# A change to a kernel

A Trainium2 kernel in raw Bass. Each change is traced through the code before it is run; then its result is given, and at the end why.

## The inputs

From the reference program:

~~~python
D_MODEL = 2048
BATCH = 1
SEQ = 256
DEPTH = 2
CHUNK = 64
N_MIXERS = 3
EPS = 1e-6
DA_HEAD_DIM = 128
DA_HEADS = D_MODEL // (2 * DA_HEAD_DIM)
DA_VALUE_DIM = 2 * DA_HEAD_DIM
Q_BLOCK = 128
S5_GROUP = 16
S5_GROUPS = D_MODEL // S5_GROUP
S5_STATE = 64
S5_DT_MIN = 0.001
S5_DT_MAX = 0.1
RET_QK_DIM = 256
RET_HEADS = D_MODEL // RET_QK_DIM
RET_V_DIM = 2 * RET_QK_DIM
ROPE_BASE = 10000.0
D_FF = 4 * D_MODEL
N_A = (DEPTH + N_MIXERS - 1) // N_MIXERS
N_B = (DEPTH + N_MIXERS - 2) // N_MIXERS
N_C = DEPTH // N_MIXERS
F32 = jnp.float32
DEPTH_2 = 1
FOX_HEAD_DIM = 128
FOX_WIDTH = D_MODEL // 2
FOX_HEADS = FOX_WIDTH // FOX_HEAD_DIM
RWKV_HEAD_DIM = 64
RWKV_WIDTH = D_MODEL // 2
RWKV_HEADS = RWKV_WIDTH // RWKV_HEAD_DIM
DECAY_LORA = max(32, int(round(D_MODEL ** 0.5 * 1.8 / 32)) * 32)
AAA_LORA = max(32, int(round(D_MODEL ** 0.5 * 1.8 / 32)) * 32)
RMS_EPS = 1e-6
GN_EPS = 64e-5
L2_EPS = 1e-12
FOX_COLS = sum(FOX_SIZES)
RWKV_COLS = sum(RWKV_SIZES)
def setup_inputs(seed=0):
    out = dict(first_inputs(seed))
    for name, value in second_inputs(seed + 1).items():
        if name != "x":
            out[name + "_2"] = value
    return out
def setup_inputs(seed=0):
    import zlib
    import numpy as np
    out = dict(_drawn_inputs(seed))
    spreads = {}
    factors = {'a_subln': 3.411,
     'b_a_re': 64.0,
     'b_a_im': 30.12,
     'b_log_dt': 36.576,
     'b_b_re': 41.192,
     'b_b_im': 44.288,
     'b_c_re': 42.984,
     'b_c_im': 45.912,
     'fox_forget_bias_2': 21.92,
     'rwkv_w2_2': 4.965,
     'rwkv_a0_2': 5.784,
     'rwkv_r_k_2': 3.746,
     'rwkv_ln_w_2': 4.389,
     'rwkv_ln_b_2': 8.0}
    for name, (base, spread) in spreads.items():
        noise = np.random.default_rng([zlib.crc32(name.encode()), seed]).standard_normal(out[name].shape)
        drawn = base * np.exp(spread * noise) if base else spread * noise
        out[name] = __import__('jax').numpy.asarray(drawn.astype(out[name].dtype))
    for name, factor in factors.items():
        out[name] = (out[name] * factor).astype(out[name].dtype)
    return out
~~~

## The kernel

This version passes the check below. Parts that the changes do not touch are left out, as marked.

~~~python
import math
from contextlib import ExitStack
import concourse.bass as bass
from concourse import mybir
F32 = mybir.dt.float32
F32R = mybir.dt.float32r
ALU = mybir.AluOpType
ACT = mybir.ActivationFunctionType
AX = mybir.AxisListType.X
P = 128
S = 256
MT = S // P
D = 2048
KT = D // P
NW = 512
# ... lines 16 to 32 left out
H1 = D // 2
# ... lines 34 to 37 left out
R_HD = 64
R_HEADS = H1 // R_HD
R_PAIRS = R_HEADS // 2
# ... lines 41 to 45 left out
TC = 64
LEVELS = 5
# ... lines 48 to 62 left out
S5_HP = S5_PAIRS // 2
S5_BASE = S5_STEPS + 6
S5_HIGH = 72 + 1
S5_TURNED = S5_HIGH + 54
S5_CHOSEN = S5_TURNED + 7
# ... lines 68 to 74 stand in the diff
        self.value = {name: i + 1 for i, name in enumerate(names)}
        assert len(self.value) == len(names)
        self.passed = 0
    def __getitem__(self, name):
        return self.value[name]
    def mark(self, sem, ins, *name):
        self.passed += 1
        assert self.value[name] == self.passed, (name, self.passed, self.value[name])
        ins.then_inc(sem, 1)
# ... lines 84 to 112 left out
def fox_steps():
# ... lines 114 to 117 left out
        sums, turns, probs, scores = n >= 3, 2 <= n <= F_ITEMS + 1, 1 <= n <= F_ITEMS, n < F_ITEMS
        pe += [("fv", n - 3)] * sums + [("ft", n - 2)] * turns + [("fs", n)] * scores
        act += [("fv", n - 3)] * sums + [("ft", n - 2)] * turns + [("fe", n)] * scores
        dve += [("fr", n - 1), ("fp", n - 1)] * probs
        dve += ([("fc", n)] * (n % 2) + [("fm", n), ("fx", n), ("fn", n)]) * scores
    act += [("sz", 0), ("sz", 1)]
# ... lines 124 to 129 stand in the diff
        pe += [("lin", m), ("cum", m), ("tot", m)] + [("T", m, i) for i in range(8)]
        act += [("decay",)] * (m == 0) + [("sqrt", m), ("sigw", m), ("sgH", m), ("siga", m)]
        act += [("sz", i) for i in range(MT)] * (m == 0)
        act += [("E2", m), ("E1", m), ("E0", m), ("E3", m), ("lam", m)] + [("T", m, i) for i in range(8)]
        dve += [("kk0", m), ("kk2", m), ("kks", m), ("kkm", m), ("kkr", m), ("kk", m), ("sgL", m)]
        dve += [("ka", m), ("k'", m), ("b", m), ("sum", m, 0), ("sum", m, 1), ("bo0", m), ("bo1", m), ("bon", m)]
        dve += [("kkh", m), ("rh", m), ("bh", m), ("kh", m), ("bt", m), ("kt", m)]
        dve += [("zz", i) for i in range(MT)] * (m == 0)
    ends = [[("mu", m), ("nm", m), ("yc", m), ("y2", m), ("vs", m), ("bv", m), ("sr", m), ("yn", m), ("yw", m),
             ("yb", m), ("yv", m), ("ob", m)] for m in range(MT)]
    for m in range(MT):
# ... lines 141 to 152 stand in the diff
        act += [(name, m, q) for name in "UW" for q in range(2)] + [("sd", 0)] * m
        act += [(name, m, q) for name in "MY" for q in range(2)]
        dve += [("R", m, c) for c in range(2)]
        for c in range(2):
            dve += [("sl", m, c), ("sn", m, c), ("S", m, c)]
# ... lines 158 to 177 left out
        self.chunk = 0
# ... lines 179 to 188 left out
def build(nc, I, out):
    with ExitStack() as ctx:
# ... lines 191 to 199 left out
        def at(region, offset_kib, name, shape, dt=F32):
            base, size = regions[region]
            nbytes = 4 * math.prod(shape[1:])
            assert offset_kib * 1024 + nbytes <= size, (name, offset_kib, nbytes, size)
            return nc.alloc_sbuf_tensor_at(name, shape, dt, offset=base + int(offset_kib * 1024))
        X = sb("X", [P, MT, D])
# ... lines 206 to 211 left out
        stg = at("stg", 0, "stgs", [P, 2, MT, NW])
# ... lines 213 to 283 left out
        rr = at("hid", 0, "rr", [P, MT, H1])
        kr = at("hid", 8, "kr", [P, MT, H1])
        vr = at("hid", 16, "vr", [P, MT, H1])
        zb = at("hid", 24, "zb", [P, MT, H1])
        kkrT = [at("mix", 16 * m, f"kkrT{m}", [P, R_PAIRS, 2, P]) for m in range(MT)]
# ... lines 289 to 294 left out
        sg = [at("mix", 16 * m + 8, f"sg{m}", [P, H1]) for m in range(MT)]
        sa = [at("mix", 16 * m + 12, f"sa{m}", [P, H1]) for m in range(MT)]
        zs = at("mix", 24, "zs", [P, MT, H1])
        kkh = [at("mix", 32, "kkh0", [P, H1]), at("hid", 0, "kkh1", [P, H1])]
        bt = [at("mix", 36, "bt0", [P, H1]), at("gain", 4, "bt1", [P, H1])]
# ... lines 300 to 310 stand in the diff
        yy = [at("hid", 4, "yy0", [P, H1]), at("mix", 32, "yy1", [P, H1])]
        y2 = at("mix", 36, "y2", [P, H1])
        lnw = at("mix", 8, "lnw", [P, H1])
        lnb = at("mix", 12, "lnb", [P, H1])
        prev = at("gain", 0, "prev", [P, MT, NW])
# ... lines 316 to 323 left out
        rsm = sb("rsm", [P, 10, R_HEADS])
# ... lines 325 to 328 left out
        eye64 = sb("eye64", [P, TC])
# ... lines 330 to 335 left out
        level = sb("level", [P, LEVELS + 2, P])
# ... lines 337 to 344 left out
        RPE, RACT, RDVE = Steps(rpe_names), Steps(ract_names), Steps(rdve_names)
        srs = sb("srs", [P, 3, S5_PAIRS])
        g_dram = nc.dram_tensor("g_scratch", (P, S5_L, S5_C, 2, S5_P), F32, kind="Internal").ap()
        f_dram = nc.dram_tensor("f_scratch", (2, P, S5_HP, 2, S5_L * S5_C), F32, kind="Internal").ap()
        k_dram = nc.dram_tensor("k_scratch", (2, 8, P, S5_L * S5_C), F32, kind="Internal").ap()
        r_dram = nc.dram_tensor("r_scratch", (P, S5_PAIRS, 2, S5_N), F32, kind="Internal").ap()
# ... lines 351 to 376 left out
        acc = [[ctx.enter_context(nc.psum_tensor(f"acc{a}{m}", [P, NW], F32)) for m in range(MT)] for a in range(2)]
        tp = [ctx.enter_context(nc.psum_tensor(f"tp{b}", [P, 2, S], F32)) for b in range(2)]
        wk = [ctx.enter_context(nc.psum_tensor(f"wk{b}", [P, 2, S], F32)) for b in range(2)]
# ... lines 380 to 446 left out
        r_pe, r_act, r_dve = sem("r_pe"), sem("r_act"), sem("r_dve")
# ... lines 448 to 458 left out
        def _(sp):
            t = Tally()
            def load(c, j, src):
                sp.wait_ge(split_done, c * UNITS + (j + 1))
                sp.dma_start(raw[:, j % RAW], src).then_inc(raw_in[j % RAW], 16)
# ... lines 464 to 483 left out
            def load_g(b):
                n = b % 3
                src = g_dram.rearrange("(h q e g) s c r p -> h (g s c) q e (r p)", h=2, e=2, g=2)
                for h in range(2):
                    sp.dma_start(gt[:, n, 2 * h:2 * h + 2].rearrange("p e r s -> p e (r s)"), src[h, :, b]).then_inc(gt_in[n], 16)
            def load_r(b):
                n = b % 4
                src = r_dram.rearrange("p (h q e) c s -> p h q (e c s)", h=2, e=2)[:, :, b]
                sp.dma_start(rt[:, n].rearrange("p (h e) c s -> p h (e c s)", h=2), src).then_inc(rt_in[n], 16)
            def load_f(b):
                n = b % 3
                src = f_dram.rearrange("h p (q e) r s -> p h q (e r s)", e=2)[:, :, b]
                sp.dma_start(ft[:, n].rearrange("p (h e) r s -> p h (e r s)", h=2), src).then_inc(ft_in[n], 16)
# ... lines 497 to 521 left out
            for q in range(QT):
                cols = slice(q * NW, (q + 1) * NW)
                sp.dma_start(X[:, :, cols], I["x"][0].rearrange("(m p) n -> p m n", p=P)[:, :, cols]).then_inc(x_in[q], 16)
                if q:
                    sp.dma_start(gain[:, cols], I["norm_mix"][0:1, cols].broadcast_to([P, NW])).then_inc(gain_first[q], 16)
# ... lines 527 to 575 left out
        def _(pool):
# ... lines 577 to 587 left out
            def second_layer_masks():
                mk = [0]
                def mlink(ins):
                    mk[0] += 1
                    ins.then_inc(mask_step, 1)
                    pool.wait_ge(mask_step, mk[0])
                def keep(t, pattern, base, mult, fill=0.0, op=ALU.is_ge):
                    mlink(nc.gpsimd.affine_select(out=t, in_=t, compare_op=op, fill=fill, base=base,
                                                  pattern=pattern, channel_multiplier=mult))
                def blocks(t, v):
                    mlink(nc.gpsimd.memset(t, 0.0))
                    for g in range(2):
                        h = slice(64 * g, 64 * g + 64)
                        mlink(nc.gpsimd.memset(t[h, h], v))
                mlink(nc.gpsimd.memset(cmask[:], 0.0))
                keep(cmask[:], [[-1, P]], 0, 1, NEG)
                mlink(nc.gpsimd.memset(tri[:], 1.0))
                keep(tri[:], [[1, P]], 0, -1)
                mlink(nc.gpsimd.memset(eye64[:], 0.0))
                keep(eye64[:], [[-1, TC]], 0, 1, 1.0, ALU.not_equal)
                keep(eye64[:], [[-1, TC]], -TC, 1, 1.0, ALU.not_equal)
                for e in range(2):
                    blocks(mask2[:, e], 1.0)
                    keep(mask2[:, e], [[1, P]], e - 1, -1)
                for e, by in enumerate((1, -1)):
                    blocks(decay[:, e], 1.0)
                    keep(decay[:, e], [[by, P]], -1, -by)
                mlink(nc.gpsimd.memset(tot[:], 0.0))
                for g in range(2):
                    mlink(nc.gpsimd.memset(tot[64 * g:64 * g + 64, g:g + 1], NEG_DECAY))
                mlink(nc.gpsimd.memset(shift[:], 0.0))
                keep(shift[:], [[1, P]], -1, -1, 1.0, ALU.not_equal)
                keep(shift[:], [[1, P]], 0, -1, -1.0, ALU.not_equal)
                mlink(nc.gpsimd.memset(corner[:], 0.0))
                keep(corner[:], [[-P, P]], -(P - 1), 1, 1.0, ALU.not_equal)
# ... lines 623 to 635 stand in the diff
                assert mk[0] == MASK_STEPS, mk[0]
            def s5_tables():
                n = [0]
                def link(ins):
                    n[0] += 1
# ... lines 641 to 656 left out
                ar, ai = sv[:, 19].unsqueeze(1).broadcast_to(wide), sv[:, 12].unsqueeze(1).broadcast_to(wide)
                def times_a(dst, src):
                    for r in range(2):
                        for i in range(4):
                            c = slice(4 * i, 4 * i + 4)
                            link(nc.gpsimd.tensor_tensor(sb_t2[:, c], ar, src[:, c, r], ALU.mult))
# ... lines 663 to 697 left out
                for a in range(2):
                    for lvl in range(3):
# ... lines 700 to 702 left out
                        by = [e0[:, c].unsqueeze(1).unsqueeze(3).broadcast_to(sh) for c in range(2)]
# ... lines 704 to 737 left out
                for i in range(S5_PAIRS // 8):
# ... lines 739 to 751 left out
                    src = k_dram.rearrange("h q (a g c) n -> g c (h q a) n", a=4, g=2)[g][:, :, 0:(S5_L - e) * S5_C]
                    pool.dma_start(Tt[rows, :, e * S5_C:], src).then_inc(toep_in, 16)
                    if i == 5:
                        pool.dma_start(gain[:], norms[2].broadcast_to([P, D])).then_inc(gain_in, 16)
# ... lines 756 to 779 left out
            def previous_tokens():
                for n in range(8):
# ... lines 782 to 784 left out
                    pool.dma_start(prev[1:P], stg[0:P - 1, par]).then_inc(prev_in, 16)
                    pool.dma_start(prev[0:1, 1], stg[P - 1:P, par, 0]).then_inc(prev_in, 16)
                    if n:
                        pool.dma_start(mixmu[:], I["rwkv_shift_mix_2"][:, n * NW:(n + 1) * NW].broadcast_to([P, NW])).then_inc(mixmu_in, 16)
            def delta_parameters():
                def bcast(name, dst, s):
                    pool.dma_start(dst, I[name].broadcast_to([P, H1])).then_inc(s, 16)
# ... lines 792 to 799 left out
                for m in range(MT):
# ... lines 801 to 806 left out
                    pool.dma_start(par[:], I["rwkv_r_k_2"].rearrange("o h n -> o (h n)").broadcast_to([P, H1])).then_inc(r_par_in, 16)
                pool.wait_ge(r_pe, RPE["L", 0])
                bcast("rwkv_ln_w_2", lnw[:], r_ln_in)
                bcast("rwkv_ln_b_2", lnb[:], r_ln_in)
            for n, g in enumerate(norms):
# ... lines 812 to 817 left out
                if n and n != 2:
                    pool.dma_start(gain[:], g.broadcast_to([P, D])).then_inc(gain_in, 16)
                if n == 4:
                    pool.dma_start(gain2[:], I["norm_gain_2"][0:1].broadcast_to([P, D])).then_inc(gain_in, 16)
# ... lines 822 to 829 left out
        def _(pe):
# ... lines 831 to 1159 left out
            pe.wait_ge(mask_step, MASK_STEPS)
# ... lines 1161 to 1241 left out
            C = [tp[0], tp[1], wk[0], wk[1]]
            C = [b[:].rearrange("p a s -> p (a s)") for b in C]
            B = [acc[0][0], acc[0][1], acc[1][0], acc[1][1]]
            B = [b[:] for b in B] + C
            def wait(name_act=None, name_dve=None):
                if name_act:
                    pe.wait_ge(r_act, RACT[name_act])
                if name_dve:
                    pe.wait_ge(r_dve, RDVE[name_dve])
            def prep_lin(m):
                pe.wait_ge(r_low_in[m], 64)
                wait(name_dve=("one",))
                if m:
                    wait(("T", m - 1, 7))
# ... lines 1256 to 1262 left out
            def prep_cum(m):
                wait(name_dve=("sgL", m))
                wait(("siga", m))
# ... lines 1266 to 1272 left out
            def prep_tot(m):
                wait(("E3", m))
# ... lines 1275 to 1277 left out
            def prep_turn(m, part):
                wait(("T", m, 3) if part else ("E3", m))
                pairs = ((kkh[m][:], "kkh"), (rr[:, m], "rh")) if part else ((E1[m][:], "bh"), (E2[m][:], "kh"))
                for i, (src, name) in enumerate(pairs):
                    wait(name_dve=(name, m))
                    for q in range(2):
                        if not part and i and q:
                            wait(("lam", m))
# ... lines 1286 to 1306 left out
            def turn_half(src, parts=range(4)):
                for g in parts:
                    turn(t.group + g, [(src[:, m, (2 * g + k) * P:(2 * g + k + 1) * P], tp[g % 2][:, k, m * P:m * P + P])
                                       for k in range(2) for m in range(MT)])
            pe.wait_ge(r_act, RACT["T", 1, 7])
            pe.wait_ge(f_dve, FDVE["og", 1])
            turn_half(fo, range(2))
            pe.wait_ge(acc_free, 2 * t.fill + 4)
            half = [slice(0, TC), slice(TC, P)]
            quads = [(a, b) for a in range(2) for b in range(2)]
# ... lines 1317 to 1322 stand in the diff
                        if j == 2:
                            wait(("Y", m - 1, 1))
                        wait(name_dve=("O", m - 1, 1) if j == 3 else ("S", m - 1, 1))
                    elif j == 2:
                        turn_half(fo, range(2, 4))
                    elif j == 3:
                        pe.wait_ge(group_free, t.group + 6)
                    b0 = (0, 2, 6, 4)[j]
                    for pp in range(2):
                        for v in range(2):
                            for e, c in quads:
                                p = 2 * j + pp
                                o = B[b0 + e][half[c], (2 * pp + v) * P:(2 * pp + v + 1) * P]
                                last = nc.tensor.matmul(o, bkT[m][half[e], p, v, half[c]], kkrT[m][half[e], p, :, half[c]],
                                                        start=True, stop=True)
                    RPE.mark(r_pe, last, "A", m, j)
                wait(name_dve=("A", m, 0, 1))
                for p in range(R_PAIRS):
                    for e, c in quads:
                        last = nc.tensor.matmul(B[e][half[c], p * TC:(p + 1) * TC], kkrT[m][half[e], p, 0, half[c]],
                                                bkT[m][half[e], p, 0, half[c]], start=True, stop=True)
                RPE.mark(r_pe, last, "L", m)
                wait(name_dve=("A", m, 3, 1))
                for h in range(R_HEADS):
                    for c in range(2):
# ... lines 1348 to 1390 stand in the diff
                for p in range(R_PAIRS):
                    for c, e in quads:
                        cols = slice(p * P + 64 * e, p * P + 64 * e + 64)
                        nc.tensor.matmul(B[2 + c][half[e], p * TC:(p + 1) * TC], kr[half[c], m, cols], vr[half[c], m, cols],
                                         start=True, stop=False)
                    for c, e in quads:
                        cols = slice(p * P + 64 * e, p * P + 64 * e + 64)
                        last = nc.tensor.matmul(B[2 + c][half[e], p * TC:(p + 1) * TC], bt[m][half[c], cols], nW[half[c], cols],
                                                start=False, stop=True)
                RPE.mark(r_pe, last, "N", m)
                for h in heads:
                    cols = slice((nat(h) % 8) * TC, (nat(h) % 8 + 1) * TC)
                    for c in range(2):
                        nc.tensor.matmul(B[6 + nat(h) // 8][half[c], cols], A4[h // 8][half[c], h % 8, 1], nW[half[c], head(h)],
                                         start=True, stop=False)
                    for c in range(2):
                        last = nc.tensor.matmul(B[6 + nat(h) // 8][half[c], cols], A4[h // 8][half[c], h % 8, 3], vr[half[c], m, head(h)],
                                                start=False, stop=True)
                RPE.mark(r_pe, last, "Y", m)
                for c in range(2):
                    if c == 0:
                        wait(("M", m, 1))
                        if m:
                            wait(name_dve=("S", m - 1, 1))
                    else:
                        wait(name_dve=("S", m, 0))
# ... lines 1417 to 1421 left out
                    wait(name_dve=("R", m, 1))
# ... lines 1423 to 1500 left out
        def _(act):
            t = Tally()
            def split(c, half, small=False, units=None):
                for j in units or range(half * HALF, half * HALF + HALF):
                    loads = j // RAW + 1
                    act.wait_ge(raw_in[j % RAW], c * (16 * UNITS // RAW) + (16 * loads * (2 if small else 1) + t.extra))
                    act.wait_ge(unit_used, c * UNITS + (j + 1))
                    n = LC if small else NW
                    nc.scalar.copy(wH[:, j % SPLIT, :, 0:n], raw[:, j % RAW, :, 0:n]).then_inc(high_done, 1)
# ... lines 1510 to 1553 left out
            def high(n, nh, bank, dst):
                act.wait_ge(group_done, n + 1)
                nc.scalar.copy(dst, tp[bank][:]).then_inc(group_high, 1)
# ... lines 1557 to 1600 left out
            def mlp(after=None, ready=added, tail=False):
                lead_ends(ready)
                c0, f0, g0, q0 = t.chunk, t.fill, t.group, t.square
                def block_of(b, after=None, entry=False, tail=False):
# ... lines 1605 to 1607 left out
                    for c in range(8):
# ... lines 1609 to 1617 left out
                        if c < 4:
# ... lines 1619 to 1621 left out
                            for m in range(MT):
                                nc.scalar.activation(stg[:, c % 2, m], acc[c % 2][m][:], ACT.Relu).then_inc(relu_done, 1)
# ... lines 1624 to 1642 left out
            act.dma_start(lamv[:], I["a_lambda"].rearrange("o a d -> o (a d)").broadcast_to([P, 4 * DA_HD])).then_inc(lam_in, 16)
            act.dma_start(subg[:], I["a_subln"].broadcast_to([P, DA_VD])).then_inc(lam_in, 16)
# ... lines 1645 to 1661 left out
            def qk_turned(w, kind):
                for g in range(2):
# ... lines 1664 to 1666 left out
                    nc.scalar.copy(dst[:, k:k + 2], tp[g][:]).then_inc(group_free, 1)
# ... lines 1668 to 1686 left out
            def turned_probs(i):
# ... lines 1688 to 1691 left out
                nc.scalar.copy(pT[:, i % 2].rearrange("p k q -> p (k q)")[:, 0:nk], tp[i % 2][:, 0, 0:nk]).then_inc(group_free, 1)
# ... lines 1693 to 1771 left out
            nc.scalar.copy(rs4, tp[0][:, 0, 0:S5_L]).then_inc(rs_in, 1)
# ... lines 1773 to 1842 left out
            def gate(c):
# ... lines 1844 to 1848 left out
                for m in range(MT):
                    bank = acc[0][m][:] if c else tp[m][:].rearrange("p a s -> p (a s)")
                    nc.scalar.activation(stg[:, (c // 2) % 2, m], bank, ACT.Sigmoid).then_inc(acc_free, 1)
# ... lines 1852 to 1862 left out
            act.dma_start(mixmu[:], I["rwkv_shift_mix_2"][:, 0:NW].broadcast_to([P, NW])).then_inc(f_in, 16)
            act.dma_start(lmu[:], I["rwkv_shift_mix_2"][:, 4 * H1:].broadcast_to([P, 2 * LORA])).then_inc(f_in, 16)
            act.dma_start(fbias[:], I["fox_forget_bias_2"].broadcast_to([P, F_HEADS])).then_inc(f_in, 16)
# ... lines 1866 to 1880 left out
            def second_turned(c):
                if c < 4:
                    for g in range(2):
# ... lines 1884 to 1886 left out
                        nc.scalar.copy(dst[:, k:k + 2], tp[g][:]).then_inc(group_free, 1)
# ... lines 1888 to 1891 left out
            def second_out(c):
# ... lines 1893 to 1895 left out
                for m in range(MT):
                    r = rboth[:, m:m + 1]
                    src = acc[c % 2][m][:]
# ... lines 1899 to 1913 left out
                    elif c > 16:
                        nc.scalar.activation(dst, src, ACT.Sigmoid, scale=r).then_inc(acc_free, 1)
                    else:
                        nc.scalar.activation(dst, src, ACT.Copy, scale=r).then_inc(acc_free, 1)
                if c > 16:
                    n = c - 17
                    act.wait_ge(acc_free, 2 * (f0 + 16 + n) + 6)
                    act.dma_start(gates[n // 4][:, :, (n % 4) * NW:(n % 4 + 1) * NW], stg[:, c % 2]).then_inc(gate_out[c % 2], 16)
# ... lines 1922 to 1952 left out
            C = [tp[0], tp[1], wk[0], wk[1]]
            C = [b[:].rearrange("p a s -> p (a s)") for b in C]
            B = [acc[0][0], acc[0][1], acc[1][0], acc[1][1]]
            B = [b[:] for b in B] + C
# ... lines 1957 to 1960 left out
            def prep_slot(p):
# ... lines 1962 to 1970 left out
                if s == 1:
                    act.wait_ge(r_dve, RDVE["kks", m])
                    RACT.mark(r_act, nc.scalar.activation(rsm[:, 1], rsm[:, 0], ACT.Sqrt), "sqrt", m)
                    act.wait_ge(r_pe, RPE["lin", m])
# ... lines 1975 to 1978 left out
                    act.wait_ge(r_act, RACT["sigw", m])
# ... lines 1980 to 1982 left out
                if s == 3:
                    act.wait_ge(r_dve, RDVE["sum", m, 1])
                    RACT.mark(r_act, nc.scalar.activation(E2[m][:], E1[m][:], ACT.Exp, scale=-NEG_DECAY), "E2", m)
                    RACT.mark(r_act, nc.scalar.activation(E1[m][:], E1[m][:], ACT.Exp, scale=NEG_DECAY), "E1", m)
                    act.wait_ge(r_dve, RDVE["bon", m])
                    factor("E0", bt[m], 0, m)
                    factor("E3", par, 2, m)
                if s == 6:
                    act.wait_ge(r_pe, RPE["tot", m])
                    RACT.mark(r_act, nc.scalar.activation(lamT[:, m].rearrange("p a c -> p (a c)"), C[3][:, 0:2 * R_PAIRS], ACT.Exp), "lam", m)
                if s in (7, 9):
                    if s == 7:
                        act.wait_ge(r_dve, RDVE["bt", m])
                    for i in range(2 * s - 14, 2 * s - 10):
                        dst = (bkT if i < 4 else kkrT)[m][:, 4 * (i % 2):4 * (i % 2) + 4, (i // 2) % 2]
                        act.wait_ge(r_pe, RPE["T", m, i])
                        RACT.mark(r_act, nc.scalar.copy(dst, C[i % 4].rearrange("p (a t) -> p a t", a=4)), "T", m, i)
# ... lines 2000 to 2006 left out
            def end(m):
                act.wait_ge(r_dve, RDVE["vs", m])
                RACT.mark(r_act, nc.scalar.activation(rsm[:, 5], rsm[:, 4], ACT.Sqrt, bias=gn_eps, scale=1.0 / R_HD), "sd", m)
            for m in range(MT):
# ... lines 2011 to 2017 stand in the diff
                if m:
                    end(m - 1)
                act.wait_ge(r_pe, RPE["M", m])
                for c in range(2):
                    RACT.mark(r_act, nc.scalar.copy(MM[:, c].rearrange("p a s -> p (a s)"), B[c]), "M", m, c)
                act.wait_ge(r_pe, RPE["Y", m])
                for q in range(2):
                    RACT.mark(r_act, nc.scalar.copy(yy[m][:, q * NW:(q + 1) * NW], B[6 + q]), "Y", m, q)
# ... lines 2026 to 2035 left out
            split(t.chunk, 1, units=(4,))
            end(MT - 1)
            split(t.chunk, 1, units=(5, 6))
            high_half(8)
            split(t.chunk, 1, units=(7,))
# ... lines 2041 to 2074 left out
        def _(dve):
            t = Tally()
            def split(c, half, small=False, units=None):
                for j in units or range(half * HALF, half * HALF + HALF):
                    dve.wait_ge(high_done, c * UNITS + (j + 1))
                    n = LC if small else NW
                    nc.vector.tensor_tensor(wL[:, j % SPLIT, :, 0:n], raw[:, j % RAW, :, 0:n],
                                            wH[:, j % SPLIT, :, 0:n].bitcast(F32), ALU.subtract).then_inc(split_done, 1)
# ... lines 2083 to 2095 left out
            def head_chunks(slot, last):
                for k in range(12):
                    c = t.chunk + k
                    split(c, 1, units=(4, 5))
                    slot(k, 0)
                    split(c, 1, units=(6, 7))
# ... lines 2102 to 2109 stand in the diff
                    split(t.chunk, 1, units=(4 + i,))
                last(4)
            def slot_chunks(slot, evac):
                for k in range(8):
                    c = t.chunk + k
                    split(c, 1, units=(4, 5, 6))
                    slot(3 * k)
                    split(c, 1, units=(7,))
                    split(c + 1, 0, units=(0, 1))
                    slot(3 * k + 1)
                    split(c + 1, 0, units=(2, 3))
# ... lines 2121 to 2125 left out
            def low(nh, bank, dH, dL):
                dve.wait_ge(group_high, nh + 1)
                nc.vector.tensor_tensor(dL, tp[bank][:], dH.bitcast(F32), ALU.subtract).then_inc(group_free, 1)
# ... lines 2129 to 2140 left out
            def lead_gain(q, g=gain, fill=None, glu=None):
                cols = slice(q * NW, (q + 1) * NW)
                for m in range(MT):
# ... lines 2144 to 2147 left out
                    nc.vector.tensor_tensor(xn[:, m, cols], X[:, m, cols], g[:, cols], ALU.mult).then_inc(xn_done, 1)
# ... lines 2149 to 2180 left out
            def add_to_x(c, par, cols):
                done(c)
                for m in range(MT):
                    nc.vector.tensor_tensor(X[:, m, cols], X[:, m, cols], acc[par][m][:], ALU.add).then_inc(acc_free, 1)
# ... lines 2185 to 2251 left out
            lv = lamv[:].rearrange("p (a b) d -> p a b d", b=2)
            nc.vector.tensor_tensor(lamp[:], lv[:, :, 0], lv[:, :, 1], ALU.mult).then_inc(lam_step, 1)
# ... lines 2254 to 2258 left out
            def first_root(i):
# ... lines 2260 to 2263 left out
                if i == 3:
                    dve.wait_ge(lam_exp, 1)
                    nc.vector.tensor_tensor(nlam, lame[:, 1:2], lame[:, 0:1], ALU.subtract).then_inc(lam_step, 1)
# ... lines 2267 to 2269 left out
            def own(*name):
                dve.wait_ge(d_dve, DDVE[name])
# ... lines 2272 to 2404 left out
            def phases():
                dve.wait_ge(s5_turn, 1)
                for g in range(2):
                    half = slice(64 * g, 64 * g + 64)
                    src = wk[0][half].rearrange("p a s -> p (a s)")[:, 0:3 * P].rearrange("p (v s g) -> p v s g", v=3, g=2)
                    nc.vector.tensor_copy(srs[half], src[:, :, :, g]).then_inc(s5_back, 1)
            def turned_matrices(b, dst, sign):
                for g in range(2):
                    half = slice(64 * g, 64 * g + 64)
                    src = wk[b % 2][half].rearrange("p a s -> p (a s)").rearrange("p (s g c) -> p s g c", g=2, c=S5_C)
# ... lines 2415 to 2447 left out
            def kernels(h):
# ... lines 2449 to 2453 left out
                src = wk[h][:].rearrange("p a s -> p (a s)").rearrange("p (q n) -> p q n", q=8)
# ... lines 2455 to 2536 left out
            for k in range(S5_B + 5):
# ... lines 2538 to 2542 left out
                if k >= 6 and k % 2 == 0:
# ... lines 2544 to 2546 left out
                    nc.vector.tensor_tensor(tokens(hL), acc[1][1][:].rearrange("p (k s n) -> p k s n", k=2, s=S5_L),
                                            tokens(hH).bitcast(F32), ALU.subtract).then_inc(group_free, 1)
# ... lines 2549 to 2558 left out
            def glu(c):
# ... lines 2560 to 2562 left out
                for m in range(MT):
# ... lines 2564 to 2568 left out
                    nc.vector.tensor_tensor(X[:, m, cols], X[:, m, cols], g, ALU.add).then_inc(glu_added, 1)
# ... lines 2570 to 2578 left out
            dve.wait_ge(mask_step, MASK_STEPS)
# ... lines 2580 to 2619 left out
            def shift_mix(n):
# ... lines 2621 to 2627 left out
                nc.vector.tensor_tensor(o, prev[:], stg[:, c % 2], ALU.subtract).then_inc(shift_mul, 1)
# ... lines 2629 to 2633 left out
                nc.vector.tensor_tensor(o, o, stg[:, c % 2], ALU.add).then_inc(shift_out, 2)
# ... lines 2635 to 2678 left out
            C = [tp[0], tp[1], wk[0], wk[1]]
            C = [b[:].rearrange("p a s -> p (a s)") for b in C]
            B = [acc[0][0], acc[0][1], acc[1][0], acc[1][1]]
            B = [b[:] for b in B] + C
            hd = lambda t: t.rearrange("p (h n) -> p h n", n=R_HD)
            wide = lambda t: t.unsqueeze(2).broadcast_to([P, R_HEADS, R_HD])
            over = lambda t: t.unsqueeze(1).broadcast_to([P, 8, TC])
            eight = lambda b: b.rearrange("p (a t) -> p a t", a=8)
            TT = nc.vector.tensor_tensor
            def step(ins, *name):
                RDVE.mark(r_dve, ins, *name)
            def own(*name):
                dve.wait_ge(r_dve, RDVE[name])
            def normed_keys(m):
                if m:
                    dve.wait_ge(r_pe, RPE["T", m - 1, 7])
# ... lines 2695 to 2701 left out
            def keys_scaled(m):
                kk = kkh[m]
                dve.wait_ge(r_act, RACT["sqrt", m])
# ... lines 2705 to 2709 left out
                dve.wait_ge(r_act, RACT["sgH", m])
                step(TT(sgL[m][:], sg[m][:], sgH[m][:].bitcast(F32), ALU.subtract), "sgL", m)
            def keys_mixed(m):
                dve.wait_ge(r_act, RACT["siga", m])
# ... lines 2714 to 2719 left out
            def running(m):
                dve.wait_ge(r_pe, RPE["cum", m])
# ... lines 2722 to 2732 left out
            def decayed(m):
                dve.wait_ge(r_act, RACT["E3", m])
# ... lines 2735 to 2738 left out
            def prep_slot(p):
# ... lines 2740 to 2742 left out
                if p == 10:
                    for i in range(MT):
                        dve.wait_ge(r_act, RACT["sz", i])
# ... lines 2746 to 2790 left out
            def end_gated(m):
# ... lines 2792 to 2794 left out
                dve.wait_ge(r_act, RACT["sd", m])
                step(nc.vector.reciprocal(rsm[:, 7], rsm[:, 5]), "sr", m)
                own("sr", m)
                step(TT(hd(y[:]), hd(y[:]), wide(rsm[:, 7]), ALU.mult), "yn", m)
                dve.wait_ge(r_ln_in, 32)
                own("yn", m)
                step(TT(y[:], y[:], lnw[:], ALU.mult), "yw", m)
                own("yw", m)
                step(TT(y[:], y[:], lnb[:], ALU.add), "yb", m)
                own("yb", m)
                step(TT(y[:], y[:], y2[:], ALU.add), "yv", m)
                own("yv", m)
                step(TT(zb[:, m], zb[:, m], y[:], ALU.mult), "ob", m)
            low_half(0, range(2))
            for m in range(MT):
                for j in range(4):
# ... lines 2811 to 2814 left out
                    dve.wait_ge(r_pe, RPE["A", m, j])
                    b0 = (0, 2, 6, 4)[j]
                    for e in range(2):
                        dst = A4[e][:, 2 * j:2 * j + 2].rearrange("p a (v w) t -> p (a v) w t", v=2)
                        step(TT(dst, B[b0 + e].rearrange("p (a w t) -> p a w t", a=4, w=2),
                                mask2[:, :, 0:TC].unsqueeze(1).broadcast_to([P, 4, 2, TC]), ALU.mult), "A", m, j, e)
                dve.wait_ge(r_pe, RPE["L", m])
                if m == 0:
                    for b in range(2):
# ... lines 2824 to 2848 stand in the diff
                    end_square(0)
                    end_sums(0)
                    end_gated(0)
                dve.wait_ge(r_pe, RPE["R", m])
                for c in range(2):
                    dst = kkrT[m][:, :, 1, c * TC:(c + 1) * TC]
                    step(TT(dst, dst, eight(B[4 + c]), ALU.add), "R", m, c)
                for c in range(2):
                    new = ST[:, 1 - c]
                    if c:
                        own("S", m, 0)
                    if c or m:
                        dve.wait_ge(r_pe, RPE["O", m, 0] if c else RPE["O", m - 1, 1])
                    else:
                        dve.wait_ge(shift_mul, 17)
                    step(TT(new, ST[:, c], lamT[:, m, :, c:c + 1].broadcast_to([P, R_PAIRS, R_HD]), ALU.mult), "sl", m, c)
                    dve.wait_ge(r_pe, RPE["N", m])
                    own("sl", m, c)
                    step(TT(new, new, eight(B[2 + c]), ALU.add), "sn", m, c)
                    dve.wait_ge(r_pe, RPE["S", m, c])
                    own("sn", m, c)
                    step(TT(new, new, eight(B[c]), ALU.add), "S", m, c)
                dve.wait_ge(r_pe, RPE["O", m, 1])
                dve.wait_ge(r_act, RACT["Y", m, 1])
                for e in range(2):
                    dst = yy[m][:].rearrange("p (a e s) -> p a e s", e=2, s=R_HD)[:, :, e]
                    step(TT(dst, dst, eight(B[4 + e]), ALU.add), "O", m, e)
# ... lines 2876 to 2890 left out
            def gated(c, g):
                dve.wait_ge(unit_used, (c0 + c) * UNITS + ((g + 1) * HALF + SPLIT))
                dve.wait_ge(gates_in[c % 2], 32 * (c // 2 + 1))
                for m in range(MT):
                    v = gg[:, c % 2, g, m]
                    TT(v, v, acc[g][m][:], ALU.mult).then_inc(acc_free, 1)
            def mixed(c):
# ... lines 2898 to 2901 left out
                for m in range(MT):
                    TT(stg[:, c % 2, m], gg[:, c % 2, 0, m], gg[:, c % 2, 1, m], ALU.add).then_inc(mix_done, 1)
# ... lines 2904 to 2925 left out
            for m in range(MT):
                dve.wait_ge(last_done, m + 1)
                nc.vector.tensor_tensor(X[:, m, cols], X[:, m, cols], acc[1][m][:], ALU.add).then_inc(acc_free, 1)
                dve.wait_ge(acc_free, 2 * (t.fill + 3) + 5 + m)
                nc.vector.tensor_tensor(xn[:, m, cols], X[:, m, cols], gain[:, cols], ALU.mult).then_inc(xn_done, 1)
# ... lines 2931 to 2959 left out
~~~

## The check

Each version is built for the chip and then run in the instruction-level simulator with its race detector on. The run must end, and the outputs must be finite and agree with the reference within bounds. A version can fail by a data race, a semaphore race, a deadlock, NaN or inf, wrong values, a read of memory that it has not written, or a refusal by the build. The simulator fills memory that was never written with NaN and refuses most reads of bytes that still belong to an earlier tile.

## Change 1, to the kernel above

~~~diff
--- before.py
+++ after.py
@@ -68,7 +68,7 @@
 S5_CLEAR = S5_CHOSEN + 1
 S5_POWERS = [S5_BASE + 25, S5_BASE + 53]
 S5_KERNELS = [S5_BASE + 28, S5_BASE + 56]
-MASK_STEPS = 60
+MASK_STEPS = 61
 SECOND_FILL = 12 + 4 + 8 * FB + 8 + 8 * FB
 class Steps:
     def __init__(self, names):
@@ -124,6 +124,8 @@
     for m in range(MT):
         dve += [("oz", m), ("og", m)]
     return pe, act, dve
+def elim_parts(lv):
+    return 2 if 2 <= lv < LEVELS else 1
 def rwkv_steps():
     pe, act, dve = [], [], [("one",)]
     for m in range(MT):
@@ -141,12 +143,13 @@
         pe += [("A", m, j) for j in range(4)] + [("L", m), ("AV", m)]
         act += [("AV", m, e) for e in range(2)]
         dve += [("A", m, j, e) for j in range(4) for e in range(2)]
-        dve += [(name, m, k) for k in range(2) for name in ("x0", "xi")] + [(name, m, k) for k in range(2) for name in ("xt0", "xti")]
-        for lv in range(1, LEVELS + 1):
-            pe += [("Q", m, lv, k) for k in range(2)] + [("XQ", m, lv, k) for k in range(2)]
-            dve += [("Q", m, lv, k) for k in range(2)]
+        dve += [(name, m, k) for k in range(2) for name in ("gi", "x0", "xi")] + [("xt", m, k) for k in range(2)]
+        for lv in range(1, LEVELS + 2):
             for k in range(2):
-                dve += ([("X", m, lv, k)] if lv < LEVELS else []) + [("XT", m, lv, k)]
+                pe += [("G", m, lv, k)] if lv <= LEVELS else []
+                pe += [("H", m, lv, k, i) for i in range(elim_parts(lv))]
+                dve += [("Q", m, lv, k)] if lv <= LEVELS else []
+                act += [("H", m, lv, k, i) for i in range(elim_parts(lv))]
         if m:
             dve += ends[0]
         pe += [("U", m), ("W", m), ("M", m), ("R", m), ("N", m), ("Y", m), ("S", m, 0), ("O", m, 0), ("S", m, 1), ("O", m, 1)]
@@ -300,11 +303,11 @@
         par = at("gain", 0, "par", [P, H1])
         tmp = at("gain", 4, "tmp", [P, H1])
         A4 = [at("xt", 8 + 16 * e, f"A4{e}", [P, 8, 4, TC]) for e in range(2)]
-        XA = at("stg", 0, "XA", [P, R_HEADS, TC])
-        XT = at("stg", 4, "XT", [P, R_HEADS, TC])
-        QQ = at("mix", 40, "QQ", [P, R_HEADS, TC])
+        XG = [at("stg", 4 * k, f"XG{k}", [P, 8, 2, TC]) for k in range(2)]
+        QE = at("mix", 40, "QE", [P, R_HEADS, TC])
+        QO = [at("hid", 4, "QO0", [P, R_HEADS, TC]), at("hid", 8, "QO1", [P, R_HEADS, TC])]
         AV = at("mix", 44, "AV", [P, R_HEADS, R_HD])
-        nU = at("stg", 0, "nU", [P, H1])
+        nU = [at("mix", 32, "nU0", [P, H1]), at("hid", 0, "nU1", [P, H1])]
         nW = at("mix", 40, "nW", [P, H1])
         MM = at("mix", 44, "MM", [P, 2, R_PAIRS, R_HD])
         ST = at("gain", 0, "ST", [P, 2, R_PAIRS, R_HD])
@@ -623,13 +626,14 @@
                 for lv in range(LEVELS + 1):
                     w = 1 << lv
                     lm = level[:, lv + 1 if lv else 0].rearrange("p (n e w) -> p n e w", e=2, w=w)
-                    mlink(nc.gpsimd.memset(level[:, lv + 1 if lv else 0], 1.0 if lv else -1.0))
+                    mlink(nc.gpsimd.memset(level[:, lv + 1 if lv else 0], -1.0))
                     mlink(nc.gpsimd.memset(lm[:, :, 1], 0.0))
                     keep(lm[:, :, 0], [[-2 * w, P // (2 * w)], [0, w]], -w, 1)
                     keep(lm[:, :, 0], [[2 * w, P // (2 * w)], [0, w]], 2 * w - 1, -1)
                 lm = level[:, 1].rearrange("p (n e) -> p n e", e=2)
                 mlink(nc.gpsimd.memset(level[:, 1], 0.0))
                 keep(lm[:, :, 1], [[-2, P // 2]], 0, 1, -1.0, ALU.not_equal)
+                keep(level[:, 1:], [[0, LEVELS + 1], [-1, P]], 0, 1, 1.0, ALU.not_equal)
                 for t in (level, mask2):
                     mlink(nc.gpsimd.tensor_copy(t[TC:P, :, 0:TC], t[TC:P, :, TC:P]))
                 mlink(nc.gpsimd.memset(fstat[:], 0.0))
@@ -1317,6 +1321,7 @@
             heads = sorted(range(R_HEADS), key=lambda h: (h % 8, h))
             nat = lambda h: 2 * (h % 8) + h // 8
             head = lambda h: slice(nat(h) * R_HD, (nat(h) + 1) * R_HD)
+            place = lambda p, c, lv: half[1 - c] if p % 2 and lv in (2, 4) else half[c]
             for m in range(MT):
                 for j in range(4):
                     if m:
@@ -1348,43 +1353,52 @@
                         last = nc.tensor.matmul(B[6 + h // 8][half[c], (h % 8) * TC:(h % 8 + 1) * TC], A4[h // 8][half[c], h % 8, 2],
                                                 vr[half[c], m, head(h)], start=True, stop=True)
                 RPE.mark(r_pe, last, "AV", m)
-                for lv in range(1, LEVELS + 1):
+                for lv in range(LEVELS + 1):
+                    q = QO[m] if lv % 2 else QE
                     for k in range(2):
-                        wait(name_dve=("X", m, lv - 1, k) if lv > 1 else ("xi", m, k))
-                        for h in range(8 * k, 8 * k + 8):
-                            for c in range(2):
-                                last = nc.tensor.matmul(B[k][half[c], (h % 8) * TC:(h % 8 + 1) * TC], A4[k][half[c], h % 8, 0],
-                                                        XA[half[c], h], start=True, stop=True)
-                        RPE.mark(r_pe, last, "Q", m, lv, k)
-                    for k in range(2):
-                        wait(name_dve=("Q", m, lv, k))
-                        for h in range(8 * k, 8 * k + 8):
-                            cols = slice((h % 8) * TC, (h % 8 + 1) * TC)
-                            if lv < LEVELS:
+                        if lv:
+                            wait(("H", m, lv, k, elim_parts(lv) - 1), ("Q", m, lv, k))
+                        else:
+                            wait(name_dve=("xi", m, k))
+                        if lv < LEVELS:
+                            for p in range(8):
                                 for c in range(2):
-                                    nc.tensor.matmul(B[2 + k][half[c], cols], XT[half[c], h], QQ[half[c], h], start=True, stop=True)
-                            for c in range(2):
-                                last = nc.tensor.matmul(B[4 + k][half[c], cols], QQ[half[c], h], XT[half[c], h], start=True, stop=True)
-                        RPE.mark(r_pe, last, "XQ", m, lv, k)
-                wait(("AV", m, 1), ("XT", m, LEVELS, 1))
+                                    r = place(p, c, lv)
+                                    g = XG[k][r, p, 1] if lv else A4[k][r, p, 0]
+                                    last = nc.tensor.matmul(B[k][place(p, c, lv + 1), p * TC:(p + 1) * TC], g, q[r, 8 * k + p],
+                                                            start=True, stop=True)
+                            RPE.mark(r_pe, last, "G", m, lv + 1, k)
+                        parts = elim_parts(lv + 1)
+                        for i in range(parts):
+                            for p in range(8 * i // parts, 8 * (i + 1) // parts):
+                                for c in range(2):
+                                    r = place(p, c, lv)
+                                    if parts == 2:
+                                        x, cols = XG[k][r, p], slice((p % 4) * P, (p % 4 + 1) * P)
+                                    else:
+                                        x, cols = XG[k][r, p, 0] if lv else A4[k][r, p, 0], slice(p * TC, (p + 1) * TC)
+                                    last = nc.tensor.matmul(B[2 + 2 * k + i][place(p, c, lv + 1), cols], q[r, 8 * k + p], x,
+                                                            start=True, stop=True)
+                            RPE.mark(r_pe, last, "H", m, lv + 1, k, i)
+                wait(("H", m, LEVELS + 1, 1, 0))
                 for name, b0 in (("U", 0), ("W", 2)):
                     for h in heads:
                         for c in range(2):
                             src = kkh[m][half[c], head(h)] if name == "U" else AV[half[c], h]
                             last = nc.tensor.matmul(B[b0 + nat(h) // 8][half[c], (nat(h) % 8) * TC:(nat(h) % 8 + 1) * TC],
-                                                    XT[half[c], h], src, start=True, stop=True)
+                                                    XG[h // 8][half[c], h % 8, 0], src, start=True, stop=True)
                     RPE.mark(r_pe, last, name, m)
                 wait(("U", m, 1))
                 for p in range(R_PAIRS):
                     for c, e in quads:
                         cols = slice(p * P + 64 * e, p * P + 64 * e + 64)
-                        last = nc.tensor.matmul(B[c][half[e], p * TC:(p + 1) * TC], nU[half[c], cols], bt[m][half[c], cols],
+                        last = nc.tensor.matmul(B[c][half[e], p * TC:(p + 1) * TC], nU[m][half[c], cols], bt[m][half[c], cols],
                                                 start=True, stop=True)
                 RPE.mark(r_pe, last, "M", m)
                 for p in range(R_PAIRS):
                     for c, e in quads:
                         cols = slice(p * P + 64 * e, p * P + 64 * e + 64)
-                        last = nc.tensor.matmul(B[4 + c][half[e], p * TC:(p + 1) * TC], nU[half[c], cols], A4[e][half[c], p, 1],
+                        last = nc.tensor.matmul(B[4 + c][half[e], p * TC:(p + 1) * TC], nU[m][half[c], cols], A4[e][half[c], p, 1],
                                                 start=True, stop=True)
                 RPE.mark(r_pe, last, "R", m)
                 wait(("W", m, 1))
@@ -2011,7 +2025,17 @@
                 act.wait_ge(r_pe, RPE["AV", m])
                 for e in range(2):
                     RACT.mark(r_act, nc.scalar.copy(AV[:, 8 * e:8 * e + 8].rearrange("p a s -> p (a s)"), B[6 + e]), "AV", m, e)
-                for name, dst, b0 in (("U", nU, 0), ("W", nW, 2)):
+                for lv in range(1, LEVELS + 2):
+                    for k in range(2):
+                        for i in range(elim_parts(lv)):
+                            act.wait_ge(r_pe, RPE["H", m, lv, k, i])
+                            b = B[2 + 2 * k + i]
+                            if elim_parts(lv) == 2:
+                                h = nc.scalar.copy(XG[k][:, 4 * i:4 * i + 4].rearrange("p a v t -> p (a v t)"), b)
+                            else:
+                                h = nc.scalar.copy(XG[k][:, :, 1 if lv == 1 else 0], b.rearrange("p (a t) -> p a t", a=8))
+                            RACT.mark(r_act, h, "H", m, lv, k, i)
+                for name, dst, b0 in (("U", nU[m], 0), ("W", nW, 2)):
                     act.wait_ge(r_pe, RPE[name, m])
                     for q in range(2):
                         RACT.mark(r_act, nc.scalar.mul(dst[:, q * NW:(q + 1) * NW], B[b0 + q], -1.0), name, m, q)
@@ -2102,8 +2126,10 @@
                     slot(k, 1)
                     split(c + 1, 0, units=(0, 1))
                     slot(k, 2)
-                    split(c + 1, 0, units=(2, 3))
+                    if k < 11:
+                        split(c + 1, 0, units=(2, 3))
                     slot(k, 3)
+                split(t.chunk + 12, 0, units=(2, 3))
                 t.chunk += 12
                 for i in range(4):
                     last(i)
@@ -2824,25 +2850,20 @@
                         dve.wait_ge(gate_out[b], 64)
                 for k in range(2):
                     h8 = slice(8 * k, 8 * k + 8)
-                    step(TT(XA[:, h8], eight(B[k]), over(level[:, 0, 0:TC]), ALU.mult), "x0", m, k)
+                    own("A", m, 3, k)
+                    step(TT(A4[k][:, :, 0], A4[k][:, :, 0], over(eye64[:]), ALU.add), "gi", m, k)
+                    step(TT(QE[:, h8], eight(B[k]), over(level[:, 0, 0:TC]), ALU.mult), "x0", m, k)
                     own("x0", m, k)
-                    step(TT(XA[:, h8], XA[:, h8], over(eye64[:]), ALU.add), "xi", m, k)
+                    step(TT(QE[:, h8], QE[:, h8], over(eye64[:]), ALU.add), "xi", m, k)
                 for k in range(2):
-                    h8 = slice(8 * k, 8 * k + 8)
-                    step(TT(XT[:, h8], A4[k][:, :, 0], over(level[:, 1, 0:TC]), ALU.mult), "xt0", m, k)
-                    own("xt0", m, k)
-                    step(TT(XT[:, h8], XT[:, h8], over(eye64[:]), ALU.add), "xti", m, k)
+                    own("gi", m, k)
+                    step(TT(XG[k][:, :, 0], A4[k][:, :, 0], over(level[:, 1, 0:TC]), ALU.mult), "xt", m, k)
                 for lv in range(1, LEVELS + 1):
                     for k in range(2):
                         h8 = slice(8 * k, 8 * k + 8)
-                        dve.wait_ge(r_pe, RPE["Q", m, lv, k])
-                        step(TT(QQ[:, h8], eight(B[k]), over(level[:, lv + 1, 0:TC]), ALU.mult), "Q", m, lv, k)
-                    for k in range(2):
-                        h8 = slice(8 * k, 8 * k + 8)
-                        dve.wait_ge(r_pe, RPE["XQ", m, lv, k])
-                        if lv < LEVELS:
-                            step(TT(XA[:, h8], XA[:, h8], eight(B[2 + k]), ALU.subtract), "X", m, lv, k)
-                        step(TT(XT[:, h8], XT[:, h8], eight(B[4 + k]), ALU.subtract), "XT", m, lv, k)
+                        q = QO[m] if lv % 2 else QE
+                        dve.wait_ge(r_pe, RPE["G", m, lv, k])
+                        step(TT(q[:, h8], eight(B[k]), over(level[:, lv + 1, 0:TC]), ALU.mult), "Q", m, lv, k)
                 if m:
                     end_mean(0)
                     end_centre(0)
~~~

### Trace

1. Hunks in diff order.
   - `MASK_STEPS` goes from 60 to 61.
   - `elim_parts` is new: 2 for lv 2..4, else 1.
   - `rwkv_steps` drops `xt0`, `xti`, `XQ`, `X` and `XT`, and adds `gi`, `xt`, `G` and `H`.
   - Buffers: `XG[k]` at stg 0/4 KiB, `QE` at mix 40, `QO` at hid 4 and 8, `nU` at mix 32 and hid 0.
   - Masks: level fills become -1.0, and one `keep` puts 1.0 on the diagonals of `level[:, 1:]`.
   - PE: `place`, a new elimination loop over B[0..5], and U/M/R operands from `XG` and `nU[m]`.
   - ACT: H evacuations before U and W.
   - DVE: `head_chunks` moves one split; the table code is rewritten.

2. Mask count. One added `keep` is one `mlink`, so 60 + 1 = 61. The pattern `[[0, LEVELS + 1], [-1, P]]` covers level[:, 1:7], 6 planes, with value p - j. The copy `t[TC:P, :, 0:TC]` from `t[TC:P, :, TC:P]` follows it, so both halves hold the diagonal.

3. Step names.
   - PE emits lv=0: G1,k and H1,k,0 for each k; lv=1: G2,k, H2,k,0, H2,k,1; lv=5: H6,k,0 only. The list has G for 1..5 and H for 1..6, in (lv, k, i) order.
   - ACT marks AV, the H's, U, W.
   - DVE marks gi, x0, xi per k, then xt per k, then Q.
   - All three sequences equal the lists, so `mark` does not assert.

4. Is the arithmetic still the inverse?
   - After `gi`, A4 slot 0 is Tᵀ with T unit lower triangular, and QE is E0.
   - G gives `g`ᵀ·q = T·E, and H gives Eᵀ·x, the transpose of the same product.
   - `xt` with level 1 gives E0ᵀ.
   - Level lv masks with level[lv+1], block width 2^lv: 2 at lv=1, 8 at lv=3, 32 at lv=5. The -1 block plus the unit diagonal is the next factor.
   - XG slot 0 ends as E5ᵀ…E0ᵀ, the transposed inverse. At lv=4 only slot 0 is carried on, and lv=5 needs only slot 0. The values are right.

5. Are the swapped halves consistent? `place` returns `half[1 - c]` for odd p at lv 2 and 4. Level 2 outputs for p=1 land swapped in B[k] and in the H banks. DVE and ACT copy all 128 partitions in place, and the lv=2 reads use the same swapped `r`. Level 3 is unswapped, 4 swapped, and 5 and 6 unswapped. lhsT and rhs share `r`, so operand partitions agree.

6. SBUF aliases.
   - QO0 (hid 4-8) lies over rr[:,1], whose turns end before `RACT["T", 1, 7]`, which PE awaits. yy0 is written only after `RPE["Y", 0]`.
   - QO1 (hid 8-12) lies over kr[:,0], last printed read in N of m=0, before G of m=1.
   - nU[m] overwrites kkh[m] after `RPE["U", m]`, its last printed reader.
   - QE shares nW. For m=1, x0 follows `RPE["L", 1]`, after N and Y of m=0.
   - XG is first written after the `gate_out` waits. It holds 8·2·64·4 = 4096 bytes each, 8 KiB in all, equal to stg.

7. Semaphore cover of the elimination.
   - G at lv waits Q,m,lv,k, so DVE has read B[k]. H waits `H` of the last part, so ACT has emptied B[2+2k] and B[3+2k].
   - ACT part 0 rewrites only p 0..3, while PE part 1 reads p 4..7; G's reads of slot 1 completed earlier, since matmuls complete in order.
   - Q alternates QE and QO, so it never overwrites the factor still being read.
   - The removed wait on AV is implied by H6, later on ACT. U's banks B[0] and B[1] are free after Q5, and W's B[2] and B[3] after H6.

8. Legality. H with two parts writes 4·128 = 512 fp32 columns, one bank. `gi` waits `own("A", m, 3, k)` and touches slot 0; AV reads slot 2. No GpSimd PSUM operand appears.

9. `head_chunks`. At k=11 `split(c + 1, 0, units=(2, 3))` now follows slot(11, 3). Since c + 1 = t.chunk + 12, the same units are split before `last`, so the increment order of split_done is unchanged. The PE lines around that slot are left out; no printed line makes the slot depend on that split.

10. Can two row tiles meet in one PSUM bank and quadrant? Take G at lv=1, k=0, writing B[0].
   - p=0, c=0: rows 0-63 to partitions 0-63, columns 0-63.
   - p=0, c=1: rows 64-127 to partitions 64-127, columns 0-63.
   - p=1, c=0: `r = half[0]`, output `place(1, 0, 2) = half[1]`: rows 0-63 to partitions 64-127, columns 64-127.
   - p=1, c=1: rows 64-127 to partitions 0-63, columns 64-127.
   
   The second and third matmuls are neighbours, use different row tiles, and write quadrants 2 and 3 of bank B[0]. No wait stands between them; the only waits precede the p loop.

11. Does queue order close this? The Trainium skill's TensorE page says matmuls on different row groups run concurrently, with starts about 4 ns apart, although starts and ends keep program order. Its PSUM page says different row tiles may not access one bank at the same time, that software must order them, and that two such writes into one bank and quadrant raise the collision error at 4 or more fp32 columns. Here each writes 64 or 128 columns. Disjoint columns do not help, because the rule goes by bank and quadrant.

12. Does the older pattern share this? A and L write `B[b0 + e]` and `B[e]` from rows `half[e]`, one row tile per bank. M, R and N write B[c], B[4+c] and B[2+c] from rows `half[c]`. AV, U, W and Y send rows `half[c]` to partitions `half[c]`, so each quadrant has one row tile. The new loop alone breaks that separation.

13. Remaining trips. At lv=2, odd p with c=0 reads half 1 and writes half 0, beside even p from half 0: the same clash. lv=3 and lv=4 repeat it, in H as well as G. lv=0 and lv=5 have no swap and are clean.

14. Weighing. Names, counts, values, aliases and cross-engine waits hold. The one open access is the pair of neighbouring matmuls from different row tiles into one bank and quadrant, first at G,0,2,0, present on every schedule. The doubt is whether the race detector follows row tiles within TensorE. The forecast is a PSUM bank conflict there.

Verdict before the run: it fails with a data race (chance of passing: 39 in 100).

### Result

The version failed with a data race.

~~~text
PsumBankConflict: PSUM bank conflict (core 0): PE WRITE(acc00) and the earlier PE WRITE(acc00) both use PSUM bank 0, partitions 64-95, and nothing orders them: the earlier instruction is PE instruction #12826 and engine PE is only synchronized with PE instructions through #12792. PSUM collision: two Tensor Engine matmuls from different row tiles (stationary operands at SBUF partitions 64 and 0, tiling mode 64x64) write the same PSUM bank quadrant (partitions 64-127 and 64-127) without ordering. The PE array runs different row tiles of one tiling mode concurrently; on trn2 this is NRT error 1004 (PSUM_COLLISION) at 4 or more fp32 columns per matmul and silently wrong sums at 1-2 columns.
Prior Instruction I-17918 :  PE Matmult out=[dt.float32@acc00_set+32768:[[512, 64], [1, 64]]] in=[dt.float32@QO0_151_set+65536:[[1024, 64], [1, 64]], dt.float32@XG0_148_set+65600:[[1024, 64], [1, 64]]] start_tensor_calc=True stop_tensor_calc=True tile_size=(64, 64) tile_position=(64, 64) 
Current Instruction I-17919 :  PE Matmult out=[dt.float32@acc00_set+32832:[[512, 64], [1, 64]]] in=[dt.float32@QO0_151_set+64:[[1024, 64], [1, 64]], dt.float32@XG0_148_set+192:[[1024, 64], [1, 64]]] start_tensor_calc=True stop_tensor_calc=True tile_size=(64, 64) tile_position=(0, 64) 
~~~

## Trying a fix

Step 10 found it: #17918 reads partition 64 and writes `acc00` at 32768, #17919 reads partition 0 and writes 32832, both on partitions 64-127 of bank 0. The `place` line must stop swapping, so each quadrant keeps one row tile; that also mends `G` and `H` through lv 4.

~~~diff
--- before.py
+++ after.py
@@ -1322,5 +1322,5 @@
             nat = lambda h: 2 * (h % 8) + h // 8
             head = lambda h: slice(nat(h) * R_HD, (nat(h) + 1) * R_HD)
-            place = lambda p, c, lv: half[1 - c] if p % 2 and lv in (2, 4) else half[c]
+            place = lambda p, c, lv: half[c]
             for m in range(MT):
                 for j in range(4):
~~~

Each `G` and `H` matmul now takes rows `half[c]` to partitions `half[c]`, as `AV`, `U` and `W` do, so no quadrant meets two row tiles. The halves hold the same masks and the factors never leave their half, so values, counts and marks stand. The risk is a fault hidden later, in the new uses of `XG`, `QO` or `nU` against left-out lines; the printed waits cover them. Chance of passing: 83 in 100.

The patched version passed the check.

The patch cures the fault in the simulator: the check reports no row-tile conflict and the values agree (the patched version was not run on a chip). No order is added. It gives up the half swap, so `place` ignores `p` and `lv`. The swap could stay if even and odd `p` wrote separate banks, with their waits and copies changed to match.

## Why change 1 failed

The deciding rule is in the Trainium skill's PSUM page and in the message: different row tiles of one tiling mode run concurrently, and software must order their writes to one bank and quadrant. Before the change, the removed `Q` and `XQ` products sent rows `half[c]` to partitions `half[c]`, so each quadrant kept one row tile without a wait. A chip would be harmed: 64 columns is past the 4 at which error 1004 comes (not run).

The trace in hindsight. The forecast was right. Step 10 decided it: it names exactly the reported pair, and step 11 supplies the rule. Step 9 rested on left-out PE lines, and "The new loop alone breaks that separation" in step 12 could not cover matmuls in left-out lines, such as those of S and O. The result settles step 14's doubt whether the detector follows row tiles within TensorE: it does. The patched version keeps the same factors, `gi` step and `nU[m]` operands, and its pass supports steps 4 and 6 in the simulator. It no longer swaps halves, so it does not test the swap that step 5 follows.

To carry over. When a change alters the rows that a matmul reads, or the bank or partitions that it writes, list row tile, bank and output quadrant for the matmuls with no wait between them. Writes from two row tiles into one bank and quadrant, with nothing ordering them, can collide even at disjoint columns.
